# A change to a kernel

A Trainium2 kernel in Tile. Each change is traced through the code before it is run; then its result is given, and at the end why.

## The inputs

From the reference program:

~~~python
D_MODEL = 1024
BATCH = 1
SEQ = 256
DEPTH = 1
DEC_BATCH = 1
DEC_SEQ = 256
PAST_LEN = 128
GRID_W = 64
NA_HEADS = 16
NA_HEAD_DIM = 64
NA_WIDTH = NA_HEADS * NA_HEAD_DIM
WIN_R = 8
WIN_C = 16
QCB = WIN_C
KCB = 2 * WIN_C
NCB = GRID_W // QCB
SSD_EXPAND = 2
D_INNER = SSD_EXPAND * D_MODEL
SSD_HEAD_DIM = 64
SSD_HEADS = D_INNER // SSD_HEAD_DIM
SSD_GROUPS = 8
SSD_STATE = 128
SSD_CONV = 5
SSD_CHUNK = 128
CONV_CH = D_INNER + 2 * SSD_GROUPS * SSD_STATE
MEM_TOKENS = 256
MEM_HEADS = 4
MEM_HEAD_DIM = 256
MEM_WIDTH = MEM_HEADS * MEM_HEAD_DIM
N_BRANCH = 3
D_FF = 2816
IN_SIZES = (NA_WIDTH, NA_WIDTH, NA_WIDTH, MEM_WIDTH, D_INNER, CONV_CH, 2 * SSD_HEADS, N_BRANCH * D_MODEL)
IN_WIDTH = 3 * NA_WIDTH + MEM_WIDTH + D_INNER + CONV_CH + 2 * SSD_HEADS + N_BRANCH * D_MODEL
RMS_EPS = 1e-6
NEG_INF = -1e30
kernel_name = 'hybrid_na_ssd_memory_encoder'
_first_inputs = setup_inputs
_narrow_inputs = setup_inputs
~~~

The reference program's inputs, by name, type and shape:

~~~text
x_prompt: float32 [1, 256, 1024]
x_sample: float32 [1, 256, 1024]
mem_prompt: float32 [1, 256, 1024]
mem_sample: float32 [1, 256, 1024]
ffn1_norm: float32 [1, 1024]
ffn1_w_gate: float32 [1, 1024, 2816]
ffn1_w_up: float32 [1, 1024, 2816]
ffn1_w_down: float32 [1, 2816, 1024]
mix_norm: float32 [1, 1024]
w_in: float32 [1, 1024, 13376]
na_q_norm: float32 [1, 64]
na_k_norm: float32 [1, 64]
na_rpb: float32 [1, 16, 15, 31]
conv_w: float32 [1, 5, 4096]
conv_b: float32 [1, 4096]
dt_bias_f: float32 [1, 32]
dt_bias_b: float32 [1, 32]
a_log_f: float32 [1, 32]
a_log_b: float32 [1, 32]
ssd_d: float32 [1, 32]
ssd_norm: float32 [1, 2048]
mem_norm: float32 [1, 1024]
w_mem_kv: float32 [1, 1024, 2048]
mem_q_norm: float32 [1, 256]
mem_k_norm: float32 [1, 256]
w_br_na: float32 [1, 1024, 1024]
w_br_ssd: float32 [1, 2048, 1024]
w_br_mem: float32 [1, 1024, 1024]
w_out: float32 [1, 1024, 1024]
ffn2_norm: float32 [1, 1024]
ffn2_w_gate: float32 [1, 1024, 2816]
ffn2_w_up: float32 [1, 1024, 2816]
ffn2_w_down: float32 [1, 2816, 1024]
~~~

## The kernel

This version passes the check below. Parts that the changes do not touch are left out, as marked.

~~~python
from collections import deque
import numpy as np
import concourse.bass as bass
from concourse import mybir
F32 = mybir.dt.float32
F32R = mybir.dt.float32r
I32 = mybir.dt.int32
AF = mybir.ActivationFunctionType
ALU = mybir.AluOpType
AX = mybir.AxisListType
PSUM = bass.MemoryType.PSUM
D = 1024
NT = 512
KD = 8
DFF = 2816
CBLOCKS = ((0, 512), (512, 512), (1024, 512), (1536, 512), (2048, 512), (2560, 256))
RING, DEPTH, WARM = 9, 8, 9
PRODUCTS = (1, 2, 5, 6, 3, 7, 4)
BANKS = {1: "A", 2: "D", 5: "C", 6: "A", 3: "C", 7: "A", 4: "A"}
EPS = 1e-6
MAGIC = float(0x5F3759DF)
NEG = -1e30
KEY0 = (0, 8, 24, 32)
STRIP0 = (16, 8, 8, 0)
COL_V, COL_QM, COL_Z, COL_X, COL_B, COL_C, COL_DT, COL_G = (
    2048, 3072, 4096, 6144, 8192, 9216, 10240, 10304)
class Item:
    def __init__(self, src, nk, m, loads, sums=()):
        self.src, self.nk, self.m, self.loads, self.sums = src, nk, m, list(loads), list(sums)
        self.dma = False
ITEMS = []
def add_item(*args, **kw):
    ITEMS.append(Item(*args, **kw))
    return len(ITEMS) - 1
def plain(mat, k0, nk, col, m):
    n = f"c{len(ITEMS)}"
    return add_item(n, nk, m, [(n, (mat, k0, nk, col, m))])
def seven(kind, p, key, block, nh):
    out = []
    for h in range(nh):
        n = lambda b: f"{kind}{key}.{h}.{b}"
        blk = lambda b: block(int(b[1]) - 1, int(b[2]) - 1, h)
        loads, src, sums = {1: (["B11"], "B11", []), 2: (["B21"], "B21", []), 5: (["B12"], "B11", [("B11", "B12")]),
                            6: (["B22"], "B11", [("B11", "B22")]), 3: ([], "B22", []), 7: ([], "B12", [("B12", "B22")]),
                            4: (["B21."], "B11", [("B11", "B21.")])}[p]
        _, _, nk, _, m = blk("B11")
        it = add_item(n(src), nk, m, [(n(b), blk(b)) for b in loads], [tuple(n(b) for b in t) for t in sums])
        ITEMS[it].dma = bool(sums) and (kind == "sv" and key == ("qk", 1) or kind == "gu" and key in (("ffn2", 0), ("ffn2", 1)))
        out.append((kind, (*key, p, h, nh), [it]))
    return out
def make_plan():
    s = []
    def a(kind, key, mat, col, ks=((0, 8),), m=128):
        s.append((kind, key, [plain(mat, k0, nk, col, m) for k0, nk in ks]))
    def quad(kind, q, mat, col):
        for c in range(4):
            s.append((kind, (q, c), [plain(mat, 2 * c, 2, col, 512)]))
    def ffn(f):
        before = None
        for ci, (c0, w) in enumerate(CBLOCKS + ((DFF, 0),)):
            n, down = w // 256, list(range(4)) if before else []
            def next_down():
                if down:
                    mp = down.pop(0)
                    s.append(("d", (f, ci - 1, mp), [plain(f + "_w_down", before[0], before[1], 256 * mp, 256)]))
            def part(p, ci=ci, c0=c0, w=w, n=n):
                s.extend(seven("gu", p, (f, ci), lambda i, j, h: (f + ("_w_up", "_w_gate")[j], 4 * i + 4 // n * h, 4 // n, c0, w), n))
            if f == "ffn1" and ci == 0:
                for j, mat in enumerate(("_w_up", "_w_gate")):
                    for c in range(4):
                        n = 1 if j == c == 0 else 2
                        s.append(("pl", (f, j, c), [plain(f + mat, 2 * c + i, n, c0, w) for i in range(0, 2, n)]))
            else:
                for p in PRODUCTS if w else ():
                    if p == 4 and ci == 0:
                        rest = part
                        continue
                    part(p)
                    if p == 1 and ci == 1 and f == "ffn2":
                        rest(4)
                    if p in ((5, 6, 3, 7) if n == 2 else (5, 3, 7, 4)):
                        next_down()
            for _ in range(4):
                next_down()
            before = (c0 // 128, w // 128)
    def gate(br, j):
        a("gate", (br, j), "w_in", COL_G + 1024 * ("na", "ssd", "mem").index(br) + 128 * j)
    def branch(br, j):
        a("br", (br, j), "w_br_" + br, 128 * j)
    ffn("ffn1")
    quad("km", 0, "w_mem_kv", 0)
    quad("km", 1, "w_mem_kv", 512)
    quad("vm", 0, "w_mem_kv", 1024)
    quad("vm", 1, "w_mem_kv", 1536)
    a("dt", 0, "w_in", COL_DT, m=64)
    sets = [("qm", 0, COL_QM, COL_QM + 512), ("v", 0, COL_V, COL_V + 512), ("qk", 0, 0, 1024), ("qk", 1, 512, 1536)]
    def sv(i, p):
        kind, c, *cols = sets[i]
        s.extend(seven("sv", p, (kind, c), lambda i, j, h: ("w_in", 4 * i + 2 * h, 2, cols[j], 512), 2))
    for i in range(4):
        for p in PRODUCTS[:-1]:
            sv(i, p)
            if p == 1 and i:
                sv(i - 1, 4)
    for j in range(8):
        gate("mem", j)
        if j == 0:
            sv(3, 4)
        if j > 1:
            branch("mem", j - 2)
    branch("mem", 6)
    branch("mem", 7)
    light = [(f, j) for j in range(8) for f in (gate, branch)]
    for g in range(8):
        for i, (ct, col) in enumerate(((16 + g, COL_B + 128 * g), (24 + g, COL_C + 128 * g), (2 * g, COL_X + 256 * g),
                                       (2 * g + 1, COL_X + 256 * g + 128))):
            a("conv", (g, ct), "w_in", col)
            if i in (2, 3) and light:
                f, j = light.pop(0)
                f("na", j)
        a("z", (g, 0), "w_in", COL_Z + 256 * g)
        a("z", (g, 1), "w_in", COL_Z + 256 * g + 128)
    for j in range(8):
        gate("ssd", j)
    for j0 in (0, 4):
        for hf in range(2):
            for j in range(j0, j0 + 4):
                s.append(("bs", (j, hf), [plain("w_br_ssd", 8 * hf, 8, 128 * j, 128)]))
    for m in (0, 4, 1, 5, 2, 6, 3, 7):
        a("wo", m, "w_out", m * 128)
    ffn("ffn2")
    return s
PLAN = make_plan()
CHUNKS = list(dict.fromkeys(c for it in ITEMS for _, c in it.loads))
OFFS = dict(zip(CHUNKS, np.concatenate([[0], np.cumsum([128 * nk * m for _, _, nk, _, m in CHUNKS])]).tolist()))
WTOTAL = sum(128 * nk * m for _, _, nk, _, m in CHUNKS)
USES, SPLITS = {}, {}
for _i, _it in enumerate(ITEMS):
    for _n in [_it.src] + [t[1] for t in _it.sums]:
        USES[_n] = USES.get(_n, 0) + 1
    SPLITS.setdefault(_it.src, []).append(_i)
PCOLS = {}
_n = 0
for _name, _w in (("ffn1", 8), ("mix", 8), ("mem", 8), ("ffn2", 8), ("cw", 160), ("cb", 32), ("qn", 1), ("kn", 1),
                  ("mqn", 2), ("mkn", 2), ("sn", 16), ("dd", 16)):
    PCOLS[_name] = _n
    _n += _w
NPAR = _n
NCONST = 128 * 8
EARLY, PG = 4, 54
TEMPS = set("vr vm vl omr onr or rw e f e2 ca cb xt yq dg jk jn pm pmT nt npT bi st qbd kT nv mq ut mr a2h a2l s1 u2 p5 up sg af sf".split())
class Layer:
    def __init__(self, tc, ctx, aps):
        self.tc, self.nc, self.a = tc, tc.nc, aps
        nc = self.nc
        self.T, self.V, self.S, self.G = nc.tensor, nc.vector, nc.scalar, nc.gpsimd
        pool = lambda name, bufs, **kw: ctx.enter_context(tc.tile_pool(name=name, bufs=bufs, **kw))
        self.pc = pool("pc", 1)
        self.pg = pool("pg", PG)
        self.pt = pool("pt", 21)
        self.pf = pool("pf", RING)
        self.pw = pool("pw", 3)
        self.ps_ = pool("psm", 12)
        self.pm = pool("pm", 5, space=PSUM)
        self.pd = pool("pd", 3, space=PSUM)
        self.dr = pool("dr", 1, space=bass.MemoryType.DRAM)
        self.uid = 0
        self.pending = []
        self.queue, self.active, self.done = deque(), [], set()
        self.width = 3
        self.chain = deque()
        self.n_slot = 0
        self.live, self.split, self.left = {}, {}, dict(USES)
        self.base, self.su = None, {}
        self.n_made = self.n_part = self.n_split = self.n_sum = 0
    def name(self, p):
        self.uid += 1
        return f"{p}{self.uid}"
    def g(self, dt=F32, p="g", shape=(128, 512)):
        pl = self.pt if p in TEMPS else self.pg
        return pl.tile(list(shape), dt, tag="g", name=self.name(p))
    def small(self, n, p="s"):
        return self.ps_.tile([128, n], F32, tag="s%d" % (8 if n <= 8 else 32), name=self.name(p))
    def bank(self, p="m"):
        pl = self.pm if p in ("m", "q", "ac") else self.pd
        return pl.tile([128, 512], F32, tag="m", name=self.name(p))
    def par(self, name, i=0, rows=slice(0, 128)):
        c = PCOLS[name] + i
        return self.params[rows, c:c + 1]
    def link(self, n=1):
        while n and self.chain:
            self.chain.popleft()()
            n -= 1
    def tt(self, out, a, b, op):
        self.V.tensor_tensor(out=out, in0=a, in1=b, op=op)
        self.link()
    def ts(self, out, a, s1, op0, s2=None, op1=None):
        if op1 is None:
            self.V.tensor_scalar(out=out, in0=a, scalar1=s1, scalar2=None, op0=op0)
        else:
            self.V.tensor_scalar(out=out, in0=a, scalar1=s1, scalar2=s2, op0=op0, op1=op1)
        self.link()
    def stt(self, out, a, s, b, op0, op1):
        self.V.scalar_tensor_tensor(out=out, in0=a, scalar=s, in1=b, op0=op0, op1=op1)
        self.link()
    def act(self, out, x, f, **kw):
        self.S.activation(out=out, in_=x, func=f, **kw)
    def sub_hi(self, lo, x, hi):
        self.tt(lo, x, hi.bitcast(F32), ALU.subtract)
    def split_tile(self, x, p):
        hi, lo = self.g(F32R, p + "h"), self.g(F32R, p + "l")
        self.S.copy(hi, x)
        self.sub_hi(lo, x, hi)
        return hi, lo
    def split_gain(self, x, gain, p):
        hi, lo = self.g(F32R, p + "h"), self.g(F32R, p + "l")
        self.act(hi, x, AF.Copy, scale=gain)
        self.stt(lo, x, gain, hi.bitcast(F32), ALU.mult, ALU.subtract)
        return hi, lo
    def rsqrt(self, src, n, inv):
        v, y, t = self.small(n, "v"), self.small(n, "y"), self.small(n, "t")
        V, add = self.V, self.chain.append
        add(lambda: V.tensor_scalar(out=v, in0=src, scalar1=inv, scalar2=EPS, op0=ALU.mult, op1=ALU.add))
        add(lambda: V.tensor_scalar(out=y.bitcast(I32), in0=v.bitcast(I32), scalar1=-0.5, scalar2=MAGIC,
                                    op0=ALU.mult, op1=ALU.add))
        for _ in range(3):
            add(lambda: V.tensor_tensor(out=t, in0=y, in1=y, op=ALU.mult))
            add(lambda: V.scalar_tensor_tensor(out=t, in0=t, scalar=-0.5, in1=v, op0=ALU.mult, op1=ALU.mult))
            add(lambda: V.scalar_tensor_tensor(out=y, in0=t, scalar=1.5, in1=y, op0=ALU.add, op1=ALU.mult))
        return y
    def fetch(self, upto):
        while self.n_made <= min(upto, len(ITEMS) - 1):
            for n, chunk in ITEMS[self.n_made].loads[self.n_part:]:
                if len(self.live) >= RING:
                    return
                self.live[n] = t = self.pf.tile([128, 1024], F32, tag="raw", name=self.name("wr"))
                size = chunk[2] * chunk[4]
                src = self.a["w"][OFFS[chunk]:OFFS[chunk] + 128 * size].rearrange("(p n) -> p n", p=128)
                self.nc.sync.dma_start(out=t[:, :size], in_=src)
                self.n_part += 1
            self.n_made, self.n_part = self.n_made + 1, 0
    def drop(self, n):
        self.left[n] -= 1
        if not self.left[n]:
            del self.live[n]
    def sums(self, upto):
        while self.n_sum <= min(upto, len(ITEMS) - 1):
            it = ITEMS[self.n_sum]
            if it.sums:
                self.fetch(self.n_sum)
            for d, x in it.sums:
                if any(self.n_split <= j < self.n_sum for j in SPLITS[d]):
                    return
                d, v = (self.live[z][:, :it.nk * it.m] for z in (d, x))
                if it.dma:
                    self.G.dma_start(out=d, in_=v, accum_op=ALU.add)
                else:
                    self.tt(d, d, v, ALU.add)
                self.drop(x)
            self.n_sum += 1
    def ahead(self, ci):
        for i in range(self.n_split, min(ci + 3, len(ITEMS))):
# ... lines 263 to 267 left out
            if it.m == 64:
                both = self.pw.tile([128, 1024], F32R, tag="hi", name=self.name("wh"))
# ... lines 270 to 277 left out
            hi = self.pw.tile([128, 1024], F32R, tag="hi", name=self.name("wh"))
            lo = self.pw.tile([128, 1024], F32R, tag="lo", name=self.name("wl"))
# ... lines 280 to 287 left out
    def later(self, key, gen, need=()):
        self.queue.append((key, gen, need, self.n_slot))
# ... lines 290 to 304 left out
    def require(self, *keys):
        while not all(k in self.done for k in keys):
            if self.pending:
                self.evacuate()
            self.n_slot += 1
            self.step()
    def evacuate(self):
        p, self.pending = self.pending, []
        for f in p:
            f()
    def run(self):
        self.setup()
        for kind, key, items in PLAN:
# ... lines 318 to 330 left out
    def setup(self):
        nc = self.nc
        self.consts = self.pc.tile([128, NCONST], F32, name="consts")
        self.params = self.pc.tile([128, NPAR], F32, name="params")
        dma = nc.sync.dma_start
# ... lines 336 to 338 left out
        dma(out=self.params[:, :32], in_=self.a["params"][:, :32])
        for i, ks in enumerate(((0,), (1,), (2, 3), (4, 5), (6, 7))):
# ... lines 341 to 344 left out
            for n in range(2):
                for k in ks:
                    p, r = (((1, 0), (0, 1)) if k < 4 else ((2, 0), (4, 1)))[n]
                    self.factor_x(p, k % 4, k, r)
                if n == 0 and i < 3:
                    self.ahead(i - 2)
        self.depth = DEPTH
        dma(out=self.consts[:, :256], in_=self.a["consts"][:, :256])
        self.fetch(6)
        dma(out=self.params[:, 32:], in_=self.a["params"][:, 32:])
        dma(out=self.consts[:, 256:], in_=self.a["consts"][:, 256:])
        c = lambda i, n=1: self.consts[:, 128 * i:128 * (i + n)]
        self.ident, self.ones, self.gele, self.lege = c(0), c(1), c(3, 2), c(6, 2)
        self.tri = (c(2, 2), c(4, 2))
        self.tok = self.pc.tile([128, 4, 64], F32, name="tokd")
        self.dtrow = self.pc.tile([128, 128], F32, name="dtrow")
        rows = self.a["dtrow"]
        dma(out=self.dtrow, in_=bass.AP(rows.tensor, rows.offset, [[0, 128], [1, 128]]))
        self.lots = self.pc.tile([128, 4, 64], F32, name="lots")
        self.half = self.pc.tile([128, 32], F32, name="half")
        self.merged, self.gus = [None] * 8, {}
        self.o = {}
        self.scr_x = self.dr.tile([KD, 128, NT], F32, name="scr_x")
        self.scr_m = self.dr.tile([NT, D], F32, name="scr_m")
        self.scr_b = {n: self.dr.tile([8, 128, NT], F32, name="scr_" + n) for n in ("om", "on")}
        self.scr_v = self.dr.tile([NT, D], F32, name="scr_v")
        self.scr_r = self.dr.tile([2, 32, 2, 256], F32, name="scr_r")
        self.scr_n = self.dr.tile([8, 4, 128], F32, name="scr_n")
        self.scr_o = self.dr.tile([16, 128, NT], F32, name="scr_o")
        for k in range(4):
            self.later(("X", "ffn1", k), self.t_x(k))
        self.later(("R", "ffn1"), self.t_squares())
        c0 = PCOLS["sn"]
        self.ts(self.half, self.params[:, c0:c0 + 32], 0.5, ALU.mult)
    def warm(self):
        z = self.g(p="af")
        self.G.memset(z, 0.0)
        y = self.small(2, "wm")
        self.G.memset(y, 0.0)
        self.act(y[:, :1], y[:, 1:], AF.Copy)
        ps = self.bank("wm")
        for _ in range(WARM):
            self.T.matmul(ps[:, :256], z[:, :128], z[:, :256], start=True, stop=True)
    def xs_start(self, which):
        self.acc, self.gname = None, which
        self.xs = {p: [None, None] for p in (0, *PRODUCTS)}
        self.rf = self.pc.tile([128, 8], F32, name="rf" + which)
    def sq_tile(self, x):
        q = self.g(p="sq")
        self.act(q, x, AF.Square)
        if self.acc is None:
            self.acc = q
        else:
            self.tt(self.acc, self.acc, q, ALU.add)
    def factor(self, p, k):
        if k % 2 == 0:
            n = "a2" if p == 0 else "s"
            self.xs[p][k // 2] = (self.g(F32R, n + "h"), self.g(F32R, n + "l"))
        return (z[:, k % 2 * 256:k % 2 * 256 + 256] for z in self.xs[p][k // 2])
    def factor_x(self, p, k, kt, r):
        hi, lo = self.factor(p, k)
        v, g = self.x[kt][:, 256 * r:256 * r + 256], self.par(self.gname, kt)
        self.act(hi, v, AF.Copy, scale=g)
        self.stt(lo, v, g, hi.bitcast(F32), ALU.mult, ALU.subtract)
    def t_x(self, k):
        gain = lambda k: self.par(self.gname, k)
        half = lambda z: z[:, k % 2 * 256:k % 2 * 256 + 256]
        if k % 2 == 0:
            self.sf = [self.g(p="sf") for _ in range(3)]
        s5, s2, s7 = self.sf
        a1 = self.g(p="af")
        self.act(a1, self.x[k], AF.Copy, scale=gain(k))
        self.stt(half(s5), self.x[k + 4][:, 256:], gain(k + 4), a1[:, 256:], ALU.mult, ALU.subtract)
        self.stt(half(s2), half(s5), -1.0, a1[:, :256], ALU.mult, ALU.subtract)
        self.tt(half(s7), a1[:, :256], a1[:, 256:], ALU.subtract)
        if k % 2 == 0:
            return
        yield
        self.xs[5][k // 2] = self.split_tile(s5, "s")
        self.xs[6][k // 2] = self.split_tile(s2, "s")
        yield
        for kk in (k - 1, k):
            v = s2[:, kk % 2 * 256:kk % 2 * 256 + 256]
            self.stt(v, self.x[kk + 4][:, :256], gain(kk + 4), v, ALU.mult, ALU.add)
        hi, lo = self.g(F32R, "sh"), self.g(F32R, "sl")
        self.act(hi, s2, AF.Copy, scale=-1.0)
        self.stt(lo, s2, -1.0, hi.bitcast(F32), ALU.mult, ALU.subtract)
        self.xs[3][k // 2] = (hi, lo)
        self.xs[7][k // 2] = self.split_tile(s7, "s")
    def s_part(self, k, a, b):
        half = lambda z: z[:, k % 2 * 256:k % 2 * 256 + 256]
        if k % 2 == 0:
            self.sf = [self.g(p="sf") for _ in range(4)]
        s5, s2, s7, s3 = self.sf
        self.tt(half(s5), b[:, 256:], a[:, 256:], ALU.subtract)
        self.stt(half(s2), half(s5), -1.0, a[:, :256], ALU.mult, ALU.subtract)
        self.tt(half(s7), a[:, :256], a[:, 256:], ALU.subtract)
        self.stt(half(s3), half(s2), -1.0, b[:, :256], ALU.mult, ALU.subtract)
        if k % 2:
            for p, z in ((5, s5), (6, s2), (3, s3), (7, s7)):
                self.su.setdefault(p, [None, None])[k // 2] = self.split_tile(z, "s")
    def factor_of(self, p, k, t):
        if self.base is None or p in self.su:
            pair, c = (self.xs if self.base is None else self.su)[p][k // 2], k % 2 * 256
        else:
            k0, r = {1: (0, 0), 2: (4, 0), 4: (4, 1)}[p]
            pair, c = self.base[k0 + k], 256 * r
        return (z[:, c + t * 128:c + t * 128 + 128] for z in pair)
    def t_squares(self):
        for k in range(KD):
            self.sq_tile(self.x[k])
            if k % 2:
                yield
        yield from self.t_r(self.acc)
    def t_r(self, acc):
        r = self.rsqrt(self.rows_to_cols(acc)[:, 0:4], 4, 1.0 / D)
        self.link(99)
        self.V.tensor_copy(self.rf[:, :4], r)
        self.ts(self.rf[:, 4:], r, -1.0, ALU.mult)
        self.acc = None
        return
        yield
    def rows_to_cols(self, *accs):
        ps = self.bank("sum")
        for t in range(4):
            for i, acc in enumerate(accs):
                self.T.matmul(ps[:, t:t + 1], acc[:, t * 128:(t + 1) * 128], self.ones[:, 0:1],
                              start=i == 0, stop=i == len(accs) - 1)
        return ps
    def spread(self, col):
        dg = self.g(p="dg")
        for t in range(4):
            self.chain.append(lambda t=t: self.V.tensor_scalar(
                out=dg[:, t * 128:(t + 1) * 128], in0=self.ident, scalar1=col[:, t:t + 1], scalar2=None, op0=ALU.mult))
        return dg
    def spread_mm(self, dg):
        self.link(99)
        ps = self.bank("R")
        for t in range(4):
            s = slice(t * 128, (t + 1) * 128)
            self.T.matmul(ps[:, s], self.ones, dg[:, s], start=True, stop=True)
        return ps
    def t_R(self, acc):
        ps = self.rows_to_cols(acc)
        dg = self.spread(self.rsqrt(ps[:, 0:4], 4, 1.0 / D))
        yield
        ps = self.spread_mm(dg)
        self.R = self.g(p="R")
        self.V.tensor_copy(self.R, ps)
    def unit(self, cis, xs, m=128, bank="m", c0=0, keep=False):
        ps = self.bank(bank)
        n = sum(ITEMS[c].nk for c in cis)
        i = 0
        for c in cis:
            self.ahead(c)
            wh, wl = (z[:, :, c0:c0 + m] for z in (self.split[c] if keep else self.split.pop(c)))
            for kk in range(ITEMS[c].nk):
                xh, xl = xs[i]
                self.T.matmul(ps[:m], wh[:, kk, :], xh, start=i == 0, stop=False)
# ... lines 504 to 507 left out
    def product(self, p, h, nh, cis, w):
        b = BANKS[p]
        new = p in (1, 2, 5) and h == 0
        if new:
            self.acc_ps[b] = [self.bank("ac") for _ in range(2)]
        banks = self.acc_ps[b]
        ci, = cis
        self.ahead(ci)
        wh, wl = self.split.pop(ci)
        nk = ITEMS[ci].nk
        for t in range(2):
            ps = banks[t][:, :w]
            for kk in range(nk):
                k = h * nk + kk
                xh, xl = self.factor_of(p, k, t)
                go = lambda l, r, **f: self.T.matmul(ps, l, r, skip_group_check=True, **f)
                go(xh, wh[:, kk, :], start=new and kk == 0, stop=False)
                go(xh, wl[:, kk, :], start=False, stop=False)
                go(xl, wh[:, kk, :], start=False, stop=h == nh - 1 and kk == nk - 1)
            if t == 0:
                self.evacuate()
                if self.base is None:
                    self.step()
                    self.n_slot += 1
        return banks if h == nh - 1 else None
    def quad(self, key, cis, xs):
        _, c = key
        if c == 0:
            self.qb = [self.bank("q") for _ in range(4)]
        ci, = cis
        self.ahead(ci)
        wh, wl = self.split.pop(ci)
        order = [(kk, t) for kk in range(2) for t in range(4)] if c < 3 else [(kk, t) for t in range(4) for kk in range(2)]
        for kk, t in order:
            k = 2 * c + kk
            xh, xl = (z[:, t * 128:(t + 1) * 128] for z in xs[k])
            self.T.matmul(self.qb[t], xh, wh[:, kk, :], start=k == 0, stop=False)
            self.T.matmul(self.qb[t], xl, wh[:, kk, :], start=False, stop=False)
            self.T.matmul(self.qb[t], xh, wl[:, kk, :], start=False, stop=k == KD - 1)
        return self.qb if c == 3 else None
    def do_pl(self, key, cis):
# ... lines 549 to 551 left out
        qb = self.qb
        order = [(kk, t) for kk in range(2) for t in range(4)] if c < 3 else [(kk, t) for t in range(4) for kk in range(2)]
        for n, (kk, t) in enumerate(order):
# ... lines 555 to 576 left out
        o = self.gu
        def evac():
            for t in range(4):
                if j == 0:
                    o["up", t] = self.g(p="up")
                    self.S.copy(o["up", t], qb[t])
                    continue
                y = o["sg", t // 2, t % 2] = self.g(p="sg")
                self.act(y, qb[t], AF.Silu, scale=self.rf[:, t:t + 1])
                self.stt(y, o.pop(("up", t)), self.rf[:, t:t + 1], y, ALU.mult, ALU.mult)
            if j == 1:
                self.active.append((("h", f, 0), self.t_h(o, 512), (), 0))
        return evac
    def pre_gu(self, key):
        f, ci, p, h, nh = key
        self.base = None
        if p == 1 and h == 0:
            if ci == 0:
                self.evacuate()
                self.merged = [None] * 8
            self.gus[ci] = ({}, {})
        self.acc_ps = self.gus[ci][0]
        if p == 5 and h == 0 and ci < 2:
            self.require(*[("X", f, k) for k in range(4)], ("R", f))
    def do_gu(self, key, cis):
# ... lines 602 to 604 left out
        ps = self.product(p, h, nh, cis, w)
        if ps is None:
            return None
        if ci == len(CBLOCKS) - 1:
            self.xs[p] = None
        def evac():
            for t in range(2):
                v = ps[t][:, :w]
                if p in (1, 6, 5):
                    o[p, t] = self.g(p={1: "s1", 6: "u2", 5: "p5"}[p])
                    self.S.copy(o[p, t][:, :w], v)
                elif p == 4:
                    y = o["sg", 1, t]
                    self.stt(y[:, :w], v, self.rf[:, 2 + t:3 + t], y[:, :w], ALU.mult, ALU.mult)
                else:
                    y = o.pop(({2: 1, 7: 5, 3: 6}[p], t))
                    self.tt(y[:, :w], v, y[:, :w], ALU.add)
                    if p == 2:
                        o["up", t] = y
                        continue
                    r = int(p == 7)
                    self.act(y[:, :w], y[:, :w], AF.Silu, scale=self.rf[:, 4 + 2 * r + t:5 + 2 * r + t])
                    o["sg", r, t] = y
            if p == 3:
                for t in range(2):
                    y = o["sg", 0, t]
                    self.stt(y[:, :w], o.pop(("up", t))[:, :w], self.rf[:, t:t + 1], y[:, :w], ALU.mult, ALU.mult)
            if p == 4:
                self.active.append((("h", f, ci), self.t_h(o, w), (), 0))
        return evac
    def t_h(self, o, w):
        out = []
        for c in range(w // 128):
            ps = self.bank("hT")
            for r in range(2):
                for t in range(2):
                    self.T.transpose(ps[:, (2 * r + t) * 128:(2 * r + t + 1) * 128],
                                     o["sg", r, t][:, c * 128:(c + 1) * 128], self.ident)
            out.append(self.split_tile(ps, "h"))
            if c % 2 and c < w // 128 - 1:
                yield
        self.h = out
    def pre_d(self, key):
        f, ci, mp = key
        if mp == 0:
            self.require(("h", f, ci))
            if f == "ffn1" and ci == len(CBLOCKS) - 2:
                self.later("mem", self.t_mem())
    def do_d(self, key, cis):
        f, ci, mp = key
        ps = [self.unit(cis, self.h, bank="d", c0=128 * i, keep=i == 0) for i in range(2)]
        end = ci == len(CBLOCKS) - 1
        def evac():
            for i in range(2):
                m = 2 * mp + i
                x = self.x[m]
                self.stt(x, ps[i], 0.5, x, ALU.mult, ALU.add)
                if end and f == "ffn1":
                    self.sq_tile(x)
                    if m == 7:
                        self.later("u", self.t_u(self.acc))
                elif end:
                    self.nc.sync.dma_start(out=self.a["out"][m], in_=x)
        return evac
    def t_mem(self):
        raw = []
        for k in range(KD):
            t = self.g(p="mr")
            self.nc.sync.dma_start(out=t, in_=self.a["memT"][:, k, :])
            raw.append(t)
        yield
        self.mg, acc = [], None
        for k in range(KD):
            self.mg.append(self.split_gain(raw[k], self.par("mem", k), "mg"))
            q = self.g(p="mq")
            self.act(q, raw[k], AF.Square)
            if acc is None:
                acc = q
            else:
                self.tt(acc, acc, q, ALU.add)
            yield
        ps = self.rows_to_cols(acc)
        y = self.rsqrt(ps[:, 0:4], 4, 1.0 / D)
        self.link(99)
        self.rm = self.pc.tile([128, 4], F32, name="rm")
        self.V.tensor_copy(self.rm, y)
    def t_u(self, acc):
        yield from self.t_R(acc)
        yield
        self.u = [None] * KD
        for kk in range(4):
            ts = {}
            for k in (kk, kk + 4):
                t = ts[k] = self.g(p="ut")
                self.stt(t, self.x[k], self.par("mix", k), self.R, ALU.mult, ALU.mult)
                self.u[k] = self.split_tile(t, "u")
                self.nc.sync.dma_start(out=self.scr_x[k], in_=self.x[k])
                self.x[k] = None
            yield
            self.s_part(kk, ts[kk], ts[kk + 4])
            yield
        self.x = None
    def pre_km(self, key):
        self.require("mem")
    def do_km(self, key, cis):
        qb = self.quad(key, cis, self.mg)
        if qb is None:
            return None
        q = key[0]
        def evac():
            raw = []
            for t in range(4):
                r = self.g(p="kr")
                if t % 2:
                    self.act(r, qb[t], AF.Copy, scale=self.rm[:, t:t + 1])
                else:
                    self.ts(r, qb[t], self.rm[:, t:t + 1], ALU.mult)
                raw.append(r)
            self.later(("km", q), self.t_qkm(raw, "mkn", self.o.setdefault("km", {}), q))
        evac()
    def do_vm(self, key, cis):
        qb = self.quad(key, cis, self.mg)
        if qb is None:
            return None
        def evac():
            for t in range(4):
                r = self.g(p="vm")
                if t % 2:
                    self.act(r, qb[t], AF.Copy, scale=self.rm[:, t:t + 1])
                else:
                    self.ts(r, qb[t], self.rm[:, t:t + 1], ALU.mult)
                q = key[0]
                self.nc.sync.dma_start(out=self.scr_m[t * 128:(t + 1) * 128, q * 512:(q + 1) * 512], in_=r)
        evac()
    def pre_dt(self, key):
        self.require("u")
    def pre_sv(self, key):
        kind, c, p, h, nh = key
        self.base = self.u
        if p == 1 and h == 0:
            self.gus[kind, c] = ({}, {})
            self.o[kind, c] = [[None] * 4, [None] * 4]
        if p == 4 and h == 0:
            self.evacuate()
        self.acc_ps = self.gus[kind, c][0]
    def do_sv(self, key, cis):
        kind, c, p, h, nh = key
        o = self.gus[kind, c][1]
        ps = self.product(p, h, nh, cis, 512)
        if ps is None:
            return None
        if (kind, c) == ("qk", 1) and p in self.su:
            self.su[p] = None
        def evac():
            for t in range(2):
                v = ps[t]
                if p in (1, 6, 5):
                    y = o[p, t] = self.g(p={1: "s1", 6: "u2", 5: "p5"}[p])
                    self.act(y, v, AF.Copy, scale=1.0 if p == 1 else -1.0)
                    continue
                r, j = {2: (0, 0), 7: (1, 1), 3: (0, 1), 4: (1, 0)}[p]
                y = self.g(p="vr" if kind == "v" else "qr")
                if p == 4:
                    self.S.copy(y, v)
                else:
                    self.stt(y, v, 1.0 if p == 2 else -1.0, o.pop(({2: 1, 7: 5, 3: 6}[p], t)), ALU.mult, ALU.add)
                if kind == "v":
                    t0 = (2 * r + t) * 128
                    self.nc.sync.dma_start(out=self.scr_v[t0:t0 + 128, j * 512:(j + 1) * 512], in_=y)
                else:
                    self.o[kind, c][j][2 * r + t] = y
            if p in (7, 4) and kind != "v":
                j = int(p == 7)
                raw = self.o[kind, c][j]
                if kind == "qm":
                    self.later(("qm", j), self.t_qkm(raw, "mqn", self.o.setdefault("qmT", {}), j))
                    for h in (2 * j, 2 * j + 1):
                        for b in range(2):
                            self.later(("am", h, b), self.t_am(h, b), (("qm", j), ("km", j)))
                else:
                    n = "qk"[j], c
                    self.o[n] = raw
                    self.later(n, self.t_qkn(raw))
                    if p == 4:
                        for pr in range(4 * c, 4 * c + 4):
                            self.later(("na", pr), self.t_na(pr), (("q", c), ("k", c)))
        return evac
    def t_qkm(self, raw, gain, dst, q):
        ss = self.small(8, "ss")
        for t in range(4):
            for h in range(2):
                j = self.g(p="jk")
                self.act(j[:, :256], raw[t][:, h * 256:(h + 1) * 256], AF.Square, accum_out=ss[:, 2 * t + h:2 * t + h + 1])
        r = self.rsqrt(ss, 8, 1.0 / 256)
        yield
        self.link(99)
        for t in range(4):
            for h in range(2):
                v = raw[t][:, h * 256:(h + 1) * 256]
                self.ts(v, v, r[:, 2 * t + h:2 * t + h + 1], ALU.mult)
        yield
        for ct in range(4):
            ps = self.bank("tr")
            for t in range(4):
                s = slice(t * 128, (t + 1) * 128)
                self.T.transpose(ps[:, s], raw[t][:, ct * 128:(ct + 1) * 128], self.ident)
            o = self.g(p="qkT")
            self.act(o, ps, AF.Copy, scale=self.par(gain, ct % 2))
            dst[4 * q + ct] = o
            if ct % 2:
                yield
    def t_am(self, h, b):
        qT, kT = self.o["qmT"], self.o["km"]
        vl = self.g(p="vl").rearrange("p (n c) -> p n c", n=2)
        src = self.scr_m[b * 256:b * 256 + 256, h * 256:h * 256 + 256]
        self.nc.sync.dma_start(out=vl, in_=src.rearrange("(n p) c -> p n c", n=2))
        bs = slice(b * 256, (b + 1) * 256)
        ps = self.bank("am")
# ... lines 823 to 828 left out
        self.V.tensor_reduce(out=mx, in_=ps.rearrange("p (q k) -> p q k", q=2), op=ALU.max, axis=AX.X)
        self.ts(nm, mx, -1.0 / 16, ALU.mult)
        p = self.g(p="pm")
        for qt in range(2):
            self.act(p[:, qt * 256:(qt + 1) * 256], ps[:, qt * 256:(qt + 1) * 256], AF.Exp,
                     scale=1.0 / 16, bias=nm[:, qt:qt + 1], accum_out=sm[:, qt:qt + 1])
        yield
        self.V.reciprocal(rc, sm)
        for qt in range(2):
            v = p[:, qt * 256:(qt + 1) * 256]
            self.ts(v, v, rc[:, qt:qt + 1], ALU.mult)
        yield
        ps = self.bank("amT")
# ... lines 842 to 845 left out
        pT = self.g(p="pmT")
        self.S.copy(pT, ps)
        yield
        ps = self.bank("amo")
# ... lines 850 to 853 left out
        for ct in range(2):
            k = 2 * h + ct
            first = ("omr", k) not in self.o
            if first:
                self.o["omr", k] = self.g(p="omr")
            r = self.o["omr", k]
            self.S.copy(r[:, bs], ps[:, ct * 256:(ct + 1) * 256])
            if not first:
                self.nc.sync.dma_start(out=self.scr_b["om"][k], in_=self.o.pop(("omr", k)))
    def t_back(self, n, ks):
        raw = []
        for k in ks:
            raw.append(self.g(p="or"))
            self.nc.sync.dma_start(out=raw[-1], in_=self.scr_b[n][k])
        yield
        yield
        for k, r in zip(ks, raw):
            self.o[n, k] = self.split_tile(r, "om")
    def t_qkn(self, raw):
        ss = self.small(32, "ns")
        for t in range(4):
            j = self.g(p="jn")
            self.act(j, raw[t], AF.Square)
            self.V.tensor_reduce(out=ss[:, 8 * t:8 * t + 8], in_=j.rearrange("p (h d) -> p h d", h=8), op=ALU.add, axis=AX.X)
        r = self.rsqrt(ss, 32, 1.0 / 64)
        yield
        self.link(99)
        for t in range(4):
            v = raw[t].rearrange("p (h d) -> p h d", h=8)
            self.tt(v, v, r[:, 8 * t:8 * t + 8].unsqueeze(2).to_broadcast([128, 8, 64]), ALU.mult)
    def t_na(self, pr):
        V, S, T = self.V, self.S, self.T
        hf, lp = divmod(pr, 4)
        vt = [self.g(p="nv").rearrange("p (n c) -> p n c", n=4) for _ in range(2)]
        sv = self.scr_v
# ... lines 889 to 907 left out
        self.act(kT, ps, AF.Copy, scale=self.par("kn"))
# ... lines 909 to 959 left out
    def do_gate(self, key, cis):
# ... lines 961 to 968 left out
        ps = self.unit(cis, self.u)
        def evac():
            t = self.g(p="tg")
            self.act(t, ps, AF.Tanh, scale=0.5)
            self.o[("gate", br, j)] = t
        return evac
    def pre_br(self, key):
        br, j = key
        if j:
            return
        if br == "mem":
            self.require(*[("om", h) for h in range(4)])
            self.xo = [self.o.pop(("om", k)) for k in range(8)]
        else:
            self.require(*[("on", p) for p in (0, 2, 4, 6)])
            self.xo = [self.o.pop(("on", k)) for k in range(8)]
    def do_br(self, key, cis):
        br, j = key
        ps = self.unit(cis, self.xo)
        def evac():
            t = self.o.pop(("gate", br, j))
            if br == "mem":
                self.merged[j] = self.g(p="mg")
                self.stt(self.merged[j], t, 1.0, ps, ALU.add, ALU.mult)
                if j == 7:
                    self.xo = None
                    for k in (0, 2, 4, 6):
                        self.later(("on", k), self.t_back("on", (k, k + 1)), (("na", k), ("na", k + 1)))
                return
            self.stt(t, t, 1.0, ps, ALU.add, ALU.mult)
            m = self.merged[j]
            self.tt(m, m, t, ALU.add)
        return evac
    def do_bs(self, key, cis):
# ... lines 1003 to 1023 left out
        for kk in range(8):
# ... lines 1025 to 1030 left out
        if hf == 0:
            return None
        def evac():
            t, ps, m = self.o.pop(("gate", "ssd", j)), self.bs.pop(j), self.merged[j]
            self.stt(t, t, 1.0, ps, ALU.add, ALU.mult)
            self.tt(m, m, t, ALU.add)
            self.merged[j] = self.split_tile(m, "mh")
        return evac
    def pre_wo(self, m):
        if m == 0:
            self.evacuate()
            self.xo = self.os = None
            self.xs_start("ffn2")
    def do_wo(self, m, cis):
        ps = self.unit(cis, self.merged)
        def evac():
            self.stt(self.x[m], ps, 0.5, self.x[m], ALU.mult, ALU.add)
            if m < 4:
                self.factor_x(1, m, m, 0)
            else:
                self.factor_x(2, m - 4, m, 0)
                self.later(("X", "ffn2", m - 4), self.t_x(m - 4))
                self.factor_x(4, m - 4, m, 1)
            self.sq_tile(self.x[m])
            if m == 7:
                self.later(("R", "ffn2"), self.t_r(self.acc))
        return evac
    def do_dt(self, key, cis):
        ps = self.bank()
        ci, = cis
        self.ahead(ci)
        w = self.split.pop(ci)
        for k in range(KD):
            xh, xl = self.u[k]
            self.T.matmul(ps, w[:, k, :], xh, start=k == 0, stop=False, skip_group_check=True)
            self.T.matmul(ps[:64], w[:, k, :64], xl, start=False, stop=k == KD - 1, skip_group_check=True)
        def evac():
            self.later("dt", self.t_dt(ps))
        return evac
    def t_dt(self, ps):
        V, S, T = self.V, self.S, self.T
        r = slice(0, 64)
        four = lambda z: z.rearrange("p (t c) -> p t c", t=4)
        raw = self.g(p="dt")
# ... lines 1075 to 1124 left out
    def do_conv(self, key, cis):
        g, ct = key
        ps = self.unit(cis, self.u)
        def evac():
            y = self.g(p="cv")
            cw = lambda k: self.par("cw", 5 * ct + k)
            self.act(y, ps, AF.Identity, scale=cw(2), bias=self.par("cb", ct))
            yv, pv = (z.rearrange("p (b l) -> p b l", b=2) for z in (y, ps))
            for k in (0, 1, 3, 4):
                d = k - 2
                o = slice(max(0, -d), 256 - max(0, d))
                i = slice(max(0, d), 256 - max(0, -d))
                self.stt(yv[:, :, o], pv[:, :, i], cw(k), yv[:, :, o], ALU.mult, ALU.add)
            t = self.g(p="ct")
            self.act(t, y, AF.Tanh, scale=0.5)
            self.stt(y, t, 1.0, y, ALU.add, ALU.mult)
            self.o[("cv", ct)] = y
            if ct == 2 * g + 1:
                self.later(("ssd", g), self.t_ssd(g), ("dt",))
        return evac
    def do_z(self, key, cis):
        g, i = key
        ps = self.unit(cis, self.u)
        def evac():
            t = self.g(p="zt")
            self.act(t, ps, AF.Tanh, scale=0.5)
            self.stt(t, t, 1.0, ps, ALU.add, ALU.mult)
            self.o[("z", g, i)] = t
        return evac
    def rows(self, g, i, b, hp):
        t = self.g(p="rw")
        sr = self.scr_r
        src = bass.AP(sr.tensor, sr.offset + (b * 32 + 4 * g + 2 * i + hp) * 512, [[0, 128], [1, 512]])
        self.nc.sync.dma_start(out=t, in_=src)
        return t.rearrange("p (d l) -> p d l", d=2)
    def t_ssd(self, g):
        V, S, T = self.V, self.S, self.T
# ... lines 1162 to 1211 left out
        def second(e, e2, ops):
            for x, d, c in ops:
                self.stt(x, x, d, c, ALU.mult, ALU.mult)
            self.tt(e[:, 0:4:3], e[:, 0:4:3], e2, ALU.add)
# ... lines 1216 to 1250 left out
    def scale_o(self, g, i, v, r):
        self.stt(v, v, self.half[:, 2 * g + i:2 * g + i + 1], r, ALU.mult, ALU.mult)
# ... lines 1253 to 1256 left out
        raw = []
# ... lines 1258 to 1265 left out
def layer_kernel(tc, aps):
    from contextlib import ExitStack
    with ExitStack() as ctx:
        lay = Layer(tc, ctx, aps)
        if True:
            lay.run()
def layout(inp):
# ... lines 1273 to 1276 left out
    for (mat, k0, nk, col, m), o0 in OFFS.items():
        blk = mats[mat][k0 * 128:(k0 + nk) * 128, col:col + m].reshape(nk, 128, m)
        w[o0:o0 + 128 * nk * m].reshape(128, nk, m)[:] = blk.transpose(1, 0, 2)
    def chan(a, b):
        t = np.concatenate([f(a)[0], f(b)[0]], axis=0).T
        return np.ascontiguousarray(t.reshape(KD, 128, NT).transpose(1, 0, 2))
    p = np.zeros((128, NPAR), np.float32)
    def put(name, arr):
        p[:arr.shape[0], PCOLS[name]:PCOLS[name] + arr.shape[1]] = arr
    cols = lambda v: v.reshape(-1, 128).T
# ... lines 1287 to 1292 left out
    put("qn", np.tile(f("na_q_norm")[0], 2)[:, None])
    put("kn", np.tile(f("na_k_norm")[0], 2)[:, None])
# ... lines 1295 to 1322 left out
def build(arrays):
    import concourse.bacc as bacc
    import concourse.tile as tile
    nc = bacc.Bacc("TRN2", target_bir_lowering=False, num_devices=1, dynamic_dma_scratch_size=1024)
    aps = {n: nc.dram_tensor("in_" + n, a.shape, F32, kind="ExternalInput").ap() for n, a in arrays.items()}
    aps["out"] = nc.dram_tensor("out_0", (KD, 128, NT), F32, kind="ExternalOutput").ap()
    with tile.TileContext(nc) as tc:
        layer_kernel(tc, aps)
    return nc
def kernel(**inputs):
    from concourse.bass_utils import run_bass_kernel_spmd as run
    arrays = layout(inputs)
    nc = build(arrays)
    r = run(nc, [{"in_" + n: a for n, a in arrays.items()}], core_ids=[0])
    y = np.asarray(r.results[0]["out_0"]).reshape(D, NT)
    t = np.ascontiguousarray(y.T)
    return t[None, :256].copy(), t[None, 256:].copy()
~~~

## The check

Each version is built for the chip and then run in the instruction-level simulator with its race detector on. The run must end, and the outputs must be finite and agree with the reference within bounds. A version can fail by a data race, a semaphore race, a deadlock, NaN or inf, wrong values, a read of memory that it has not written, or a refusal by the build. The simulator fills memory that was never written with NaN and refuses most reads of bytes that still belong to an earlier tile. Tile gives a tile its slot at its first write; tiles of one tag take their slots in the order in which the code first writes them, while other ready work may be reordered; a deadlock over slots is found when the kernel is built. The race detector takes semaphore waits and drains, with what follows from them, as order. Queue order serves between TensorE's matmuls and transposes, except in the row-tile case below; on another engine it does not order a compute instruction's write after an earlier compute instruction's read, whatever the distance. It also counts as data races, when nothing orders them, two engines on one PSUM bank and 32-partition quadrant, reads included; two matmuls from different row tiles of one tiling mode into one bank and quadrant; and two Pool instructions in which different Q7 cores both read or both write the same 16 partitions, the cores being counted from each operand's start partition. A wait on an engine's compute instruction covers its earlier compute instructions. Most reads of SBUF or PSUM bytes last written under another tensor's name are refused, padding included.

## Change 1, to the kernel above

~~~diff
--- before.py
+++ after.py
@@ -45,7 +45,8 @@
                             4: (["B21."], "B11", [("B11", "B21.")])}[p]
         _, _, nk, _, m = blk("B11")
         it = add_item(n(src), nk, m, [(n(b), blk(b)) for b in loads], [tuple(n(b) for b in t) for t in sums])
-        ITEMS[it].dma = bool(sums) and (kind == "sv" and key == ("qk", 1) or kind == "gu" and key in (("ffn2", 0), ("ffn2", 1)))
+        ITEMS[it].dma = bool(sums) and (kind == "sv" and key in (("qk", 1), ("vm", 0)) or
+                                       kind == "gu" and key in (("ffn1", 4), ("ffn1", 5), ("ffn2", 0), ("ffn2", 1)))
         out.append((kind, (*key, p, h, nh), [it]))
     return out
 def make_plan():
@@ -90,22 +91,23 @@
     ffn("ffn1")
     quad("km", 0, "w_mem_kv", 0)
     quad("km", 1, "w_mem_kv", 512)
-    quad("vm", 0, "w_mem_kv", 1024)
-    quad("vm", 1, "w_mem_kv", 1536)
-    a("dt", 0, "w_in", COL_DT, m=64)
-    sets = [("qm", 0, COL_QM, COL_QM + 512), ("v", 0, COL_V, COL_V + 512), ("qk", 0, 0, 1024), ("qk", 1, 512, 1536)]
+    sets = [("vm", 0, "w_mem_kv", 1024, 1536), ("qm", 0, "w_in", COL_QM, COL_QM + 512), ("v", 0, "w_in", COL_V, COL_V + 512),
+            ("qk", 0, "w_in", 0, 1024), ("qk", 1, "w_in", 512, 1536)]
     def sv(i, p):
-        kind, c, *cols = sets[i]
-        s.extend(seven("sv", p, (kind, c), lambda i, j, h: ("w_in", 4 * i + 2 * h, 2, cols[j], 512), 2))
-    for i in range(4):
+        kind, c, mat, *cols = sets[i]
+        s.extend(seven("sv", p, (kind, c), lambda i, j, h: (mat, 4 * i + 2 * h, 2, cols[j], 512), 2))
+    for i in range(5):
+        if i == 1:
+            a("dt", 0, "w_in", COL_DT, m=64)
+            sv(0, 4)
         for p in PRODUCTS[:-1]:
             sv(i, p)
-            if p == 1 and i:
+            if p == 1 and i > 1:
                 sv(i - 1, 4)
     for j in range(8):
         gate("mem", j)
         if j == 0:
-            sv(3, 4)
+            sv(4, 4)
         if j > 1:
             branch("mem", j - 2)
     branch("mem", 6)
@@ -171,7 +173,7 @@
         self.chain = deque()
         self.n_slot = 0
         self.live, self.split, self.left = {}, {}, dict(USES)
-        self.base, self.su = None, {}
+        self.base, self.sums_of = None, {"vm": {}, "u": {}}
         self.n_made = self.n_part = self.n_split = self.n_sum = 0
     def name(self, p):
         self.uid += 1
@@ -431,7 +433,7 @@
         self.stt(lo, s2, -1.0, hi.bitcast(F32), ALU.mult, ALU.subtract)
         self.xs[3][k // 2] = (hi, lo)
         self.xs[7][k // 2] = self.split_tile(s7, "s")
-    def s_part(self, k, a, b):
+    def s_part(self, k, a, b, dst):
         half = lambda z: z[:, k % 2 * 256:k % 2 * 256 + 256]
         if k % 2 == 0:
             self.sf = [self.g(p="sf") for _ in range(4)]
@@ -442,7 +444,7 @@
         self.stt(half(s3), half(s2), -1.0, b[:, :256], ALU.mult, ALU.subtract)
         if k % 2:
             for p, z in ((5, s5), (6, s2), (3, s3), (7, s7)):
-                self.su.setdefault(p, [None, None])[k // 2] = self.split_tile(z, "s")
+                dst.setdefault(p, [None, None])[k // 2] = self.split_tile(z, "s")
     def factor_of(self, p, k, t):
         if self.base is None or p in self.su:
             pair, c = (self.xs if self.base is None else self.su)[p][k // 2], k % 2 * 256
@@ -673,21 +675,26 @@
             self.nc.sync.dma_start(out=t, in_=self.a["memT"][:, k, :])
             raw.append(t)
         yield
-        self.mg, acc = [], None
-        for k in range(KD):
-            self.mg.append(self.split_gain(raw[k], self.par("mem", k), "mg"))
-            q = self.g(p="mq")
-            self.act(q, raw[k], AF.Square)
-            if acc is None:
-                acc = q
-            else:
-                self.tt(acc, acc, q, ALU.add)
+        self.mg, acc = [None] * KD, None
+        for kk in range(4):
+            for k in (kk, kk + 4):
+                q = self.g(p="mq")
+                self.act(q, raw[k], AF.Square)
+                if acc is None:
+                    acc = q
+                else:
+                    self.tt(acc, acc, q, ALU.add)
+                self.act(raw[k], raw[k], AF.Copy, scale=self.par("mem", k))
+                self.mg[k] = self.split_tile(raw[k], "mg")
+            yield
+            self.s_part(kk, raw[kk], raw[kk + 4], self.sums_of["vm"])
             yield
         ps = self.rows_to_cols(acc)
         y = self.rsqrt(ps[:, 0:4], 4, 1.0 / D)
         self.link(99)
-        self.rm = self.pc.tile([128, 4], F32, name="rm")
-        self.V.tensor_copy(self.rm, y)
+        self.rm = self.pc.tile([128, 8], F32, name="rm")
+        self.V.tensor_copy(self.rm[:, :4], y)
+        self.ts(self.rm[:, 4:], y, -1.0, ALU.mult)
     def t_u(self, acc):
         yield from self.t_R(acc)
         yield
@@ -701,7 +708,7 @@
                 self.nc.sync.dma_start(out=self.scr_x[k], in_=self.x[k])
                 self.x[k] = None
             yield
-            self.s_part(kk, ts[kk], ts[kk + 4])
+            self.s_part(kk, ts[kk], ts[kk + 4], self.sums_of["u"])
             yield
         self.x = None
     def pre_km(self, key):
@@ -722,25 +729,12 @@
                 raw.append(r)
             self.later(("km", q), self.t_qkm(raw, "mkn", self.o.setdefault("km", {}), q))
         evac()
-    def do_vm(self, key, cis):
-        qb = self.quad(key, cis, self.mg)
-        if qb is None:
-            return None
-        def evac():
-            for t in range(4):
-                r = self.g(p="vm")
-                if t % 2:
-                    self.act(r, qb[t], AF.Copy, scale=self.rm[:, t:t + 1])
-                else:
-                    self.ts(r, qb[t], self.rm[:, t:t + 1], ALU.mult)
-                q = key[0]
-                self.nc.sync.dma_start(out=self.scr_m[t * 128:(t + 1) * 128, q * 512:(q + 1) * 512], in_=r)
-        evac()
     def pre_dt(self, key):
         self.require("u")
     def pre_sv(self, key):
         kind, c, p, h, nh = key
-        self.base = self.u
+        self.base = self.mg if kind == "vm" else self.u
+        self.su = self.sums_of["vm" if kind == "vm" else "u"]
         if p == 1 and h == 0:
             self.gus[kind, c] = ({}, {})
             self.o[kind, c] = [[None] * 4, [None] * 4]
@@ -753,27 +747,33 @@
         ps = self.product(p, h, nh, cis, 512)
         if ps is None:
             return None
-        if (kind, c) == ("qk", 1) and p in self.su:
+        if kind == "vm" and p == 1:
+            self.mg[:4] = [None] * 4
+        if (kind, c) in (("qk", 1), ("vm", 0)) and p in self.su:
             self.su[p] = None
         def evac():
             for t in range(2):
                 v = ps[t]
                 if p in (1, 6, 5):
                     y = o[p, t] = self.g(p={1: "s1", 6: "u2", 5: "p5"}[p])
-                    self.act(y, v, AF.Copy, scale=1.0 if p == 1 else -1.0)
+                    n = {1: 0, 6: 4, 5: 6}[p] + t
+                    self.act(y, v, AF.Copy, scale=self.rm[:, n:n + 1] if kind == "vm" else 1.0 if p == 1 else -1.0)
                     continue
                 r, j = {2: (0, 0), 7: (1, 1), 3: (0, 1), 4: (1, 0)}[p]
-                y = self.g(p="vr" if kind == "v" else "qr")
+                y = self.g(p="vr" if kind in ("v", "vm") else "qr")
+                n = 2 * r + t + 4 * (p in (7, 3))
+                sc = self.rm[:, n:n + 1] if kind == "vm" else -1.0 if p in (7, 3) else 1.0
                 if p == 4:
-                    self.S.copy(y, v)
+                    self.act(y, v, AF.Copy, scale=sc)
                 else:
-                    self.stt(y, v, 1.0 if p == 2 else -1.0, o.pop(({2: 1, 7: 5, 3: 6}[p], t)), ALU.mult, ALU.add)
-                if kind == "v":
+                    self.stt(y, v, sc, o.pop(({2: 1, 7: 5, 3: 6}[p], t)), ALU.mult, ALU.add)
+                if kind in ("v", "vm"):
                     t0 = (2 * r + t) * 128
-                    self.nc.sync.dma_start(out=self.scr_v[t0:t0 + 128, j * 512:(j + 1) * 512], in_=y)
+                    dst = self.scr_v if kind == "v" else self.scr_m
+                    self.nc.sync.dma_start(out=dst[t0:t0 + 128, j * 512:(j + 1) * 512], in_=y)
                 else:
                     self.o[kind, c][j][2 * r + t] = y
-            if p in (7, 4) and kind != "v":
+            if p in (7, 4) and kind not in ("v", "vm"):
                 j = int(p == 7)
                 raw = self.o[kind, c][j]
                 if kind == "qm":
~~~

### Trace

1. The hunks, in order.
- `seven`: `.dma` becomes true also for ("vm", 0), ("ffn1", 4), ("ffn1", 5). Their weight sums become GpSimd accumulate DMAs on `pf` tiles (tag "raw").
- `make_plan`: the two "vm" quads become a seven-product set placed first. "dt" and `sv(0, 4)` come before set 1.
- `__init__`: `self.su` is replaced by `self.sums_of`.
- `s_part`: gains `dst`.
- `t_mem`: scales `raw` ("mr", pool `pt`) in place, splits into `mg`, builds eight split pairs "s" in `pg`; `rm` grows to [128, 8].
- `t_u`: passes `sums_of["u"]`.
- `do_vm` removed, with its four "q" banks and its `scr_m` stores.
- `pre_sv`: sets `self.base` and `self.su`.
- `do_sv`: drops Python references, scales by `rm` columns, stores "vm" results to `scr_m`.

2. Is `self.su` read before it exists? `factor_of` tests `self.base is None or p in self.su`; during ffn1 `pre_gu` sets `self.base = None`, so the test short-circuits, and the conditional picks `self.xs`. `pre_sv` sets `su` before the first product with a base. `mg`, `rm` and `sums_of["vm"]` are complete after `pre_km`'s `require("mem")`, which precedes every "vm" item.

3. Arithmetic. `s_part(kk, raw[kk], raw[kk+4])` receives gain-scaled, unnormalised data; `rm` is applied after the matmul. Column blocks: t = 0..3 are the token blocks, +4 is the negated copy. Old signs: p1 +, p6 −, p5 −, p2 +, p7 −, p3 −, p4 +. New columns:
- p1: n = t (row 0, +); it meets p2 with r = 0, n = t. Consistent.
- p6: n = 4+t (row 0, −); it meets p3 with r = 0, n = 4+t.
- p5: n = 6+t (row 1, −); it meets p7 with r = 1, n = 2+t+4 = 6+t.
- p4: r = 1, n = 2+t, +.
Banks A and C accumulate across products but each read belongs to one token row, so the scale distributes. The largest column is 7, inside [128, 8]. Stores cover rows t0 = 0, 128 (r = 0) and 256, 384 (r = 1) for both j: all of `scr_m`. Values agree.

4. Is `scr_m` written in trace order before `t_am` reads it? `t_am` is queued in the evac of "qm" p7 and p4; the last "vm" evac (p4) is pending long before that and is flushed by the next `product`'s `self.evacuate()` at the latest. `scr_m` is a DRAM pool tile, so the load gets its dependency.

5. `self.mg[:4] = [None] * 4` runs after p1, h = 1. Base products are `{1: (0, 0), 2: (4, 0), 4: (4, 1)}`: only p1 uses 0..3, and "km" is finished earlier. `su[p] = None` follows the last half of p, and each p runs once for "vm". No dangling use.

6. In-place `act(raw[k], raw[k], Copy, scale=...)` follows the Square read of `raw[k]` on ScalarE, and is read by `S.copy` and VectorE. All are tracked tile accesses, given semaphores by the framework. Input and output coincide exactly; operands are SBUF fp32.

7. Accumulate DMAs. `self.G.dma_start(out=d, in_=v, accum_op=ALU.add)` is on GpSimd, the only legal issuer per the Trainium skill, "DMA: Bandwidth & Descriptors", which also warns that an accumulate beside another access of the same bytes loses data. `d` is read by the split in `ahead` (lines left out); `sums` returns early while an earlier split of `d` is untraced, and the tile dependency orders the rest. New shape: ("ffn1", 5) has w = 256, n = 1, nk = 4, so 1024 columns, the same size as nk = 2, m = 512.

8. PSUM `pm`, 5 slots. "vm" p1 takes 2 banks (A) while the four "km" banks drain; those are evacuated at once in `do_km`. p2 takes D (2), p5 takes C (2): six, resolved because D is freed by p2's evac at `t == 0`, as bank 0 of C is the fifth slot. After p7, C is free and A stays until p4. `do_dt` takes one "m" bank, read by `t_dt`, queued with `later`. Then "qm" p1 takes 2: at most 1 + 2 + 2 = 5 until p4's evac, which runs after `t == 0` of "qm" p1. Then p2 needs 2 (dt + A 2 + D 2 = 5) and p5 needs D or dt released. At p5's t = 0 D's evac is not yet traced: bank 0 of C is written while dt, A, D hold five unless `t_dt` has been traced. The old plan had the same sequence dt, p1, p2, p5, and there are now two more slots between, so `t_dt` is stepped no later in distance; `step` is left out.

9. Pool `pt`, 21 slots, in `t_mem`. The eight "mr" tiles now live until `s_part`, plus "mq" acc and one q, plus four "sf": 14 at kk = 0, falling by two per trip. `t_mem` is queued at `pre_d` of ci = 4, mp = 0, which sits inside block ci = 5's products. There the FFN holds s1/up (2), p5 (2), u2 (2), about 6 tiles, the last four renamed as "sg". The first "sf" write comes three steps after the loads: 8 + 1 + 4 + 6 = 19, 20 with a transient q. At kk = 1 `raw[0]`, `raw[4]` are free. Close to 21, not provably over.

10. Pool `pg`, PG = 54, during `t_mem`. Live: x 8; `mg` up to 16; new "s" 16; h of ci = 4 up to 8; `xs` up to 7 × 4 = 28, freed product by product in ci = 5 (order 1, 2, 5, 6, 3, 7, 4). By p5, 16 remain; steps run twice per product. Around p7: x 8, h 8, xs 8, mg about 12, s 8: 44. After p4: h5 4, x 8, mg 16, s 16, sq 2: 46. It fits.

11. `pg` during `t_u`, queued at the last ffn1 down evac and stepped during "km" and "vm". It needs u 16 and "s" 16, with x 8 falling by two per trip, R 1, acc 1. Old: mg 16 + u 16 + s 16 = 48 plus "kr" 8 turning into "qkT" 8: 56 nominal, above 54, resolved since mg was freed after the vm quads before "u" was required. New: mg 16 + vm sums 16 = 32 until "vm" p1 ends. Eight "km" slots precede it. If `t_u` (about 11 steps) is stepped once per slot, after eight slots it has R, kk = 0, 1, 2 partly: u 8 to 12, s 8, x 2 to 4, R 1, kr 4 to 8. Total 32 + 10 + 8 + 4 + 1 + 8 = 63. Over 54 before any mg tile is freed. A write waiting for a slot blocks later first writes of tag "g"; mg[0..3] are released only after "vm" p1's matmuls. Those need weight splits (pool `pw`, other tags) and banks freed by the "kr" copies, which are `pg` tiles traced after `t_u`'s tiles.

12. Following that: "km" 1's evac writes four "kr" in `pg`. At "km" 0's evac the count is about 32 + x 6 + u 4 + R 1 + kr 4 = 47. At "km" 1's, u 8, s 8, x 4, R 1, kr/qkT 4 to 8, plus four new: 32 + 21 + 8 to 12 = 61 to 65. If these stall, the four "q" banks stay held, p1's second bank has no slot, mg is never fully read, and the cycle closes. The pace of `step` is left out, and `width = 3` with the queue order matters; the count rests on roughly one step per slot, which `run` does not print.

13. Weighing. Arithmetic, indices and ordering close. The open fault is slot pressure in `pg`: 16 more long-lived tiles overlap `t_u` and "kr", with PG unchanged, and the estimate exceeds 54 with a path back through the PSUM banks. It would be found at build, before any run; `pt` at 19 to 20 of 21 is a second, weaker risk of the same kind. A deadlock over slots is forecast, subject to the unseen pacing.

Verdict before the run: it deadlocks (chance of passing: 36 in 100).

### Result

The version deadlocked.

~~~text
DeadlockException: Deadlock detected!
Tile sl682_3460 (needed by I-3462, InstTensorTensor from kernel.py::197) is waiting for a slot of tag 'g' of pool 'pg' (bufs=54); all of that tag's slots are held by R627_3236, kr631_3268, kr632_3270, kr633_3272, kr634_3274, mgh496_2635, mgh499_2643, mgh511_2694, mgh514_2702, mgh534_2790, mgh537_2798, mgh549_2862, mgh552_2870, mgl497_2636, mgl500_2644, mgl512_2695, mgl515_2703, mgl535_2791, mgl538_2799, mgl550_2863, mgl553_2871, sh522_2750, sh524_2754, sh526_2758, sh528_2762, sh557_2898, sh559_2902, sh561_2906, sh563_2910, sh675_3447, sh677_3451, sh679_3455, sh681_3459, sl523_2751, sl525_2755, [cut]
Tile tr701_3534 (needed by I-3535, InstMatmult from kernel.py::810) is waiting for a slot of tag 'm' of pool 'pd' (bufs=3); all of that tag's slots are held by tr683_3463, tr685_3470, tr699_3527.
Tile wh707_3560 (needed by I-3562, InstTensorCopy from kernel.py::282) is waiting for a slot of tag 'hi' of pool 'pw' (bufs=3); all of that tag's slots are held by wh673_3415, wh687_3477, wh705_3543.
Tile ac704_3542 (needed by I-3554, InstMatmult from kernel.py::525) is waiting for a slot of tag 'm' of pool 'pm' (bufs=5); all of that tag's slots are held by ac703_3541, q641_3290, q642_3291, q643_3292, q644_3293.
Tile wr743_3684 (needed by I-3685, InstDMACopy from kernel.py::241) is waiting for a slot of tag 'raw' of pool 'pf' (bufs=9); all of that tag's slots are held by wr593_3050, wr600_3078, wr615_3147, wr623_3186, wr628_3238, wr645_3294, wr664_3352, wr727_3607, wr732_3631.
If the tiles on a line above must be live at the same time, raise bufs= for their tag or give some of them another tag.
  line 1335, in kernel: nc = build(arrays)
  line 1329, in build: with tile.TileContext(nc) as tc:
~~~

## Trying a fix

Steps 11 and 12 found this. In `pg`, `sl682` of `t_u` waits behind sixteen `mg` tiles, the "vm" sums (`sh522` to `sh563`, with partners partly cut), `R627` and `kr631` to `kr634`. `q641` to `q644` hold four `pm` banks, so `ac704` waits too.

~~~diff
--- before.py
+++ after.py
@@ -664,6 +664,4 @@
                 if end and f == "ffn1":
                     self.sq_tile(x)
-                    if m == 7:
-                        self.later("u", self.t_u(self.acc))
                 elif end:
                     self.nc.sync.dma_start(out=self.a["out"][m], in_=x)
@@ -750,4 +748,6 @@
         if kind == "vm" and p == 1:
             self.mg[:4] = [None] * 4
+        if kind == "vm" and p == 3:
+            self.later("u", self.t_u(self.acc))
         if (kind, c) in (("qk", 1), ("vm", 0)) and p in self.su:
             self.su[p] = None
~~~

Queued after "vm" p3, `t_u` meets 8 `mg`, 4 sums and 8 "qkT" tiles; its own 16 `u` and 16 sums make 52 of 54. `pre_dt` still waits for it, and `self.acc` is unchanged. Before that, all `x`, 32 "vm" tiles, one "sq" and up to 12 "kr" or "qkT" make 53. The unseen pacing of `step`, the `pt` temporaries and the banks after `do_dt` remain risks, yet a pass is likelier than not. Chance of passing: 77 in 100.

The patched version passed the check.

The build schedules, the run ends and the values agree. The patched version was not run on a chip. The patch cures the fault and keeps the seven "vm" products and their DMAs, but gives up the overlap of `t_u` with "km" and the early "vm" products. The forecast's "all `x`" guessed at left-out lines.

## Why change 1 failed

The deciding rule is Tile's: tiles of one tag are first written in code order, and a slot returns only after its tile's last use. One `pg` write that waits therefore holds back every later one, among them the "kr" copies that must empty the "q" banks. Before the change `t_mem` left only its 16 `mg` tiles there, and no "vm" sums overlapped `t_u`.

On a chip. The build stops while the instructions are being ordered, so no program exists and nothing reaches a chip.

The trace in hindsight. Steps 11 and 12 decided it: 16 extra `pg` tiles and the cycle through the "q" banks, which the `pm` line confirms.

Step 8 holds: bank 0 of C is the fifth slot, bank 1 is written after product 2's evacuation, and `sv(0, 4)` adds two halves. Step 9 is off by one: two `yield`s separate the loads from the first `s_part`, so the first "sf" write comes two steps after the loads, not three. Step 12's "u 4" at the first "km" evacuation is false: `R627`, `wr628` and `kr631` leave two names free, and `t_u`'s first trip takes six.

Step 12 placed the stall at the "kr" tiles; the first waiter is `sl682` in `t_u`. Steps 9 to 12 guessed the pace of `step` and `run`, both left out. The patched version leaves `t_mem` as the change wrote it and passes, so the doubt about `pt` in step 9 came to nothing.

To carry over. When a change adds tiles to a fixed-size tag that live until a much later consumer, count the live tiles at the overlap against `bufs`. Then check whether that consumer needs something that only a later first write of the same tag can release, such as a PSUM bank whose evacuation writes such a tile.
